# A change to a kernel

A Trainium2 kernel in Tile. Each change is traced through the code before it is run; then its result is given, and at the end why.

## The inputs

From the reference program:

~~~python
D_MODEL = 1024
BATCH = 1
SEQ = 256
DEPTH = 1
N_MEM = 256
EPS = 1e-6
MLSTM_HEADS = 4
MLSTM_HEAD_DIM = D_MODEL // MLSTM_HEADS
MLSTM_DIM = MLSTM_HEADS * MLSTM_HEAD_DIM
MLSTM_CHUNK = 128
CONV_WIDTH = 4
SGU_GROUPS = 8
SGU_GROUP_DIM = D_MODEL // SGU_GROUPS
SGU_DIM = SGU_GROUPS * SGU_GROUP_DIM
SGU_CHUNK = 128
N_BRANCH = 2
IN_WIDTHS = (2 * MLSTM_DIM, MLSTM_DIM, MLSTM_DIM, MLSTM_HEADS, MLSTM_HEADS, SGU_DIM, SGU_DIM, N_BRANCH * D_MODEL)
IN_DIM = sum(IN_WIDTHS)
SPLIT_POINTS = tuple(int(s) for s in np.cumsum(IN_WIDTHS)[:-1])
XATTN_HEADS = 4
XATTN_HEAD_DIM = D_MODEL // XATTN_HEADS
XATTN_DIM = XATTN_HEADS * XATTN_HEAD_DIM
MOE_GROUPS = 4
EXPERTS_PER_GROUP = 8
N_EXPERTS = MOE_GROUPS * EXPERTS_PER_GROUP
MOE_TOPK = 2
EXPERT_FF = D_MODEL // 2
MOE_BLOCK = 128
GRID_W = 64
CTX_LEN = 256
D_HYENA = 512
HYENA_ORDER = 2
FILTER_EMB = 33
FILTER_WIDTH = 64
FILTER_TARGET = 1e-2
FAST_DECAY_PCT = 0.3
SLOW_DECAY_PCT = 1.5
N_HEADS = 4
HEAD_DIM = 64
def setup_inputs(seed=0):
    out = dict(first_inputs(seed))
    for name, value in second_inputs(seed + 1).items():
        if name != "x":
            out[name + "_2"] = value
    return out
def setup_inputs(seed=0):
    import zlib
    import numpy as np
    out = dict(_drawn_inputs(seed))
    spreads = {}
    factors = {'norm_mix_g': 3.42,
     'b_gate': 8.0,
     'conv_b': 48.899,
     'mh_norm_g': 4.691,
     'sgu_norm_g': 5.064,
     'b_s': 4.104,
     'norm_x_g': 7.07,
     'norm_mem_g': 8.0,
     'b_rg': 64.0,
     'b_re': 37.744,
     'norm_f_g': 8.532,
     'b_ada_2': 3.325,
     'g_mix_post_2': 34.407,
     'g_ffn_pre_2': 2.725,
     'g_ffn_post_2': 36.074,
     'hy_conv_b_2': 28.69,
     'hy_f_b1_2': 18.183,
     'hy_f_b2_2': 19.125,
     'hy_f_b3_2': 4.639,
     'hy_f_freq_2': 25.343,
     'lambda_q1_2': 3.177,
     'lambda_k1_2': 170.824,
     'att_subln_g_2': 39.624,
     'norm_moe_g': 8.0,
     'w_rg': 3.051,
     'w_re': 3.004,
     'w1': 2.82,
     'g_mix_pre_2': 2.772,
     'hy_f_w1_2': 3.161,
     'hy_f_w2_2': 2.89,
     'hy_f_w3_2': 3.025,
     'lambda_q2_2': 8.0,
     'lambda_k2_2': 64.0}
    for name, (base, spread) in spreads.items():
        noise = np.random.default_rng([zlib.crc32(name.encode()), seed]).standard_normal(out[name].shape)
        drawn = base * np.exp(spread * noise) if base else spread * noise
        out[name] = __import__('jax').numpy.asarray(drawn.astype(out[name].dtype))
    for name, factor in factors.items():
        out[name] = (out[name] * factor).astype(out[name].dtype)
    return out
~~~

## The kernel

This version passes the check below. Parts that the changes do not touch are left out, as marked.

~~~python
import math
from contextlib import ExitStack
import numpy as np
import concourse.bass as bass
import concourse.tile as tile
from concourse import mybir
F32 = mybir.dt.float32
F32R = mybir.dt.float32r
BF16 = mybir.dt.bfloat16
I32 = mybir.dt.int32
AF = mybir.ActivationFunctionType
OP = mybir.AluOpType
AX = mybir.AxisListType
PSUM = bass.MemoryType.PSUM
P = 128
# ... lines 16 to 81 left out
def body(nc, tc, I, out, dbg=None):
    with ExitStack() as ctx:
        _body(nc, tc, I, out, ctx, dbg or {})
def _body(nc, tc, I, out, ctx, dbg):
    V, A, G, T = nc.vector, nc.scalar, nc.gpsimd, nc.tensor
    traced = []
    cst = ctx.enter_context(tc.tile_pool(name="cst", bufs=1))
    NA = 5
    wpA = ctx.enter_context(tc.tile_pool(name="wpA", bufs=NA))
    wk = ctx.enter_context(tc.tile_pool(name="wk", bufs=1))
# ... lines 92 to 103 left out
        return wk.tile(list(shape), dt, name=name, tag="xT" + g, bufs=2)
# ... lines 105 to 125 left out
    def wload(src, k, n):
        v = wtile(k, n)
        nc.sync.dma_start(v, src.rearrange("(k p) n -> p k n", p=P))
# ... lines 129 to 131 left out
    def bcast(pl, src, n, off=0, eng=None, name=None, **kw):
        t = pl.tile([P, n], F32, name=name or "bc", **kw)
        (eng or nc.gpsimd).dma_start(t, bass.AP(tensor=src.tensor, offset=src.offset + off, ap=[[0, P], [1, n]]))
        return t
    mixctx = ExitStack()
    wk.tile([P, 8], F32, name="home", tag="rs8", bufs=4)
# ... lines 138 to 140 left out
    wk.tile([P, 2, 2], F32, name="home", tag="ss4", bufs=2)
# ... lines 142 to 177 left out
    ident, ones = ca[:, 0:P], ca[:, P:2 * P]
    bif = bcast(cst, I["b_if"], 8, name="bif")
    after, pend, last = [], [], {}
# ... lines 181 to 189 left out
        return wk.tile([P, D], BF16, name="junk", tag="junk", bufs=1)
    def sumsq(src, name="ss"):
        ss = wk.tile([P, 2], F32, name=name, tag="ss", bufs=4)
        for t in range(2):
            A.activation(junk(), src[:, t, :], AF.Square, accum_out=ss[:, t:t + 1])
        return ss
    def hilo(hi, lo, src, sc=1.0):
        A.activation(hi, src, AF.Copy, scale=sc)
        V.scalar_tensor_tensor(lo, src, sc, f(hi), op0=OP.mult, op1=OP.subtract)
    def lo_of(lo, hi, src, g_, b):
        tb = wk.tile([P, S], F32, name="tb", tag="tb", bufs=1)[:, :lo.shape[1]]
        V.tensor_scalar(tb, src, g_, b, op0=OP.mult, op1=OP.add)
# ... lines 202 to 206 left out
    def rows_of(dst, gcol):
        for hf in range(2):
            p = smp("rbc")
            for k in range(4):
                T.matmul(p[:, k * P:(k + 1) * P], gcol[:, 4 * hf + k:4 * hf + k + 1].to_broadcast([P, P]), ident,
                         start=True, stop=True)
            V.tensor_copy(dst[:, hf * 512:(hf + 1) * 512], p)
    def tr4(nat, kk):
        p = tpp()
        for j in range(2):
            for t in range(2):
                T.transpose(p[:, j * S + t * P:j * S + (t + 1) * P], nat[:, t, (kk + j) * P:(kk + j + 1) * P], ident)
        return p.rearrange("p (k s) -> p k s", k=2)
    def tr_split(src, KB, gcol=None, sc=1.0, bcol=None, hl=None, name="t", g="A"):
        hi, lo = hl if hl else (xTt(name + "h", g), xTt(name + "l", g))
        for kk in range(0, KB, 2):
            pv = tr4(src, kk)
            if gcol is None:
                hilo(hi[:, kk:kk + 2, :], lo[:, kk:kk + 2, :], pv, sc)
                continue
            for j in range(2):
                k = kk + j
                if bcol is None:
                    hilo(hi[:, k, :], lo[:, k, :], pv[:, j, :], gcol[:, k:k + 1])
                else:
                    last["hi"] = A.activation(hi[:, k, :], pv[:, j, :], AF.Identity, bias=bcol[:, k:k + 1],
                                              scale=gcol[:, k:k + 1])
                    lo_of(lo[:, k, :], hi[:, k, :], pv[:, j, :], gcol[:, k:k + 1], bcol[:, k:k + 1])
        return hi, lo
    def split(w, n, place=None):
        if place:
            h, l = place()
        else:
            pl, nb = halves[0]
            halves.append(halves.pop(0))
            h = pl.tile([P, 512], F32R, name="wh", tag="wh", bufs=nb)
            l = pl.tile([P, 512], F32R, name="wl", tag="wl", bufs=nb)
        with tc.issue_after(last["sq"].ins) if "sq" in last else ExitStack():
            last["act"] = A.activation(h[:, :n], w, AF.Copy)
        last["dve"] = V.tensor_tensor(l[:, :n], w, f(h[:, :n]), op=OP.subtract)
        return h, l
    def dense(xh, xl, KB, ws, n, consume, ahead=None, tail=0):
        accs = [acc(), acc()]
        def products(k, t, h, l):
            s = slice(t * P, (t + 1) * P)
            p = accs[t][:, :n]
            T.matmul(p, xh[:, k, s], h[:, :n], start=k == 0, stop=False)
            T.matmul(p, xh[:, k, s], l[:, :n], start=False, stop=False)
            traced[:] = [T.matmul(p, xl[:, k, s], h[:, :n], start=False, stop=k == KB - 1)]
        held = []
        for k in range(KB):
            if ahead:
                ahead(k)
            held.append((k, split(ws[k // 4][:, k % 4, :], n)))
            if pend:
                pend.pop(0)()
            if k < KB - tail:
                for t in range(2):
                    products(k, t, *held[-1][1])
                held.pop()
            if k % 4 == 3 and after:
                after.pop(0)()
        for t in range(2):
            for k, hl in held:
                products(k, t, *hl)
            consume(t, accs[t][:, :n])
    def dense_T(xh, xl, KB, ws, n, consume, ahead=None):
        nb = n // P
        accs = [acc().rearrange("p (b s) -> p b s", b=2) for _ in range(0, nb, 2)]
        for k in range(KB):
            if ahead:
                ahead(k)
            h, l = split(ws[k // 4][:, k % 4, :], n)
            if pend:
                pend.pop(0)()
            for b in range(nb):
                s = slice(b * P, (b + 1) * P)
                p = accs[b // 2][:, b % 2, :]
                T.matmul(p, h[:, s], xh[:, k, :], start=k == 0 and b % 2 == 0, stop=False)
                T.matmul(p, h[:, s], xl[:, k, :], start=False, stop=False)
                T.matmul(p, l[:, s], xh[:, k, :], start=False, stop=k == KB - 1 and b in (nb - 1, b // 2 * 2 + 1))
            if k % 4 == 3 and after:
# ... lines 289 to 295 stand in the diff
            for k in range(8):
                sp[-1].append(split(ws[k // 4][:, k % 4, :], n, places[i_]))
# ... lines 298 to 309 stand in the diff
            if done:
                done(t)
    def in_pool(pl, bufs, n):
        def place():
            return [pl.tile([P, 512], F32R, name=nm, tag=nm, bufs=bufs) for nm in ("sh", "sl")]
        return [place] * n
    def tr_t(src, t, hi, lo, gcol, bcol):
        s = slice(t * P, (t + 1) * P)
# ... lines 318 to 324 stand in the diff
                A.activation(hi[:, k, s], pj, AF.Identity, bias=bcol[:, k:k + 1], scale=gcol[:, k:k + 1])
                lo_of(lo[:, k, s], hi[:, k, s], pj, gcol[:, k:k + 1], bcol[:, k:k + 1])
    def copy_to(dst, **kw):
        def c(t, p):
            A.activation(dst[:, t, :], p, AF.Copy, **{k: v[:, t:t + 1] for k, v in kw.items()})
        return c
    class pe_after:
        def __enter__(self):
            self.c = tc.issue_after(traced[-1].ins) if traced else ExitStack()
            return self.c.__enter__()
        def __exit__(self, *a):
            return self.c.__exit__(*a)
    mx = mixctx.enter_context(pool("mx"))
    halves[:] = [(wk, 4)] * 2 + [(mx, 2)]
    mx.tile([P, 16], F32, name="pad")
    def big(name, shape=(P, 2, D)):
        return mx.tile(list(shape), F32, name=name, tag="big", bufs=6)
    xh, xl = xm
    def x_hilo(k):
        hilo(xh[:, k, :], xl[:, k, :], xT0[:, k, :], col["norm_mix_g"][:, k:k + 1])
    for k in range(2):
        x_hilo(k)
    cbm = mx.tile([P, I["c_b"].shape[1]], F32, name="cbm")
    nc.sync.dma_start(cbm, I["c_b"])
    triu, maskT, maskN, sel127, nident = (cbm[:, k * P:(k + 1) * P] for k in range(5))
    rx = rsq(sumsq(x), 2, 1.0 / D, name="rx", pl=mx)
    rxh = mx.tile([P, 2], F32, name="rxh")
    V.tensor_scalar(rxh, rx, 0.5, None, op0=OP.mult)
    adac = cst.tile([P, 48, 2], F32, name="adac")
    mods = cst.tile([P, 7, 8], F32, name="mods")
    bada = col["b_ada_2"]
    def cond(pl, names):
        t = pl.tile([P, len(names), D], F32, name="cb")
        for i_, nm in enumerate(names):
            nc.gpsimd.dma_start(t[:, i_, :], bass.AP(tensor=I[nm].tensor, offset=I[nm].offset, ap=[[0, P], [1, D]]))
        return t
    def ada_steps(cb, n0, n1, k, tile_, ahead):
        w = {}
        ns = list(range(n0, n1, k))
        def load(i_):
            if i_ < len(ns):
                w[i_] = tile_()
                nc.gpsimd.dma_start(w[i_], I["l_waT"][ns[i_] * P:(ns[i_] + k) * P, :].rearrange("(k p) n -> p k n", p=P))
        def first():
            with tc.issue_after(last["act"].ins):
                A.activation(cb, cb, AF.Silu)
            with tc.issue_after(last["pool"].ins):
                for i_ in range(ahead):
                    load(i_)
        def step(i_):
            for b in range(k):
                n = ns[i_] + b
                for r_ in range(cb.shape[1]):
                    with tc.issue_after(last["dve"].ins):
                        V.scalar_tensor_tensor(junk(), w[i_][:, b, :], 1.0, cb[:, r_, :], op0=OP.mult, op1=OP.mult,
                                               accum_out=adac[:, n, r_:r_ + 1])
            load(i_ + ahead)
        return [first] + [lambda i_=i_: step(i_) for i_ in range(len(ns))]
    def make_mods():
        for r_ in range(2):
            V.tensor_tensor(adac[:, 0:16, r_], adac[:, 0:16, r_], bada[:, 0:16], op=OP.add)
            V.scalar_tensor_tensor(mods[:, r_, :], adac[:, 8:16, r_], 1.0, col["g_mix_pre_2"], op0=OP.add, op1=OP.mult)
            V.tensor_copy(mods[:, 5 + r_, :], adac[:, 0:8, r_])
    def make_mods2():
        V.tensor_tensor(adac[:, 16:40, 0], adac[:, 16:40, 0], bada[:, 16:40], op=OP.add)
        V.scalar_tensor_tensor(mods[:, 2, :], adac[:, 32:40, 0], 1.0, col["g_ffn_pre_2"], op0=OP.add, op1=OP.mult)
        V.tensor_tensor(mods[:, 3, :], adac[:, 16:24, 0], col["g_mix_post_2"], op=OP.mult)
    def make_mods3():
        V.tensor_tensor(adac[:, 40:48, 0], adac[:, 40:48, 0], bada[:, 40:48], op=OP.add)
        V.tensor_tensor(mods[:, 4, :], adac[:, 40:48, 0], col["g_ffn_post_2"], op=OP.mult)
    def none():
        pass
    with tc.issue_after(last["pool"].ins):
        cb = cond(mx, ("c_2", "c_ctx_2"))
    steps = ada_steps(cb, 0, 16, 1, lambda: wk.tile([P, 1, D], F32, name="waT", tag="xTB", bufs=2), 2)
    after += [none] * 5 + [steps[0], none]
    for i_ in range(1, 17, 2):
        after += [steps[i_], steps[i_ + 1], none]
    after.append(make_mods)
    cwc, cbc = col["conv_w"], col["conv_b"]
    rxr = mx.tile([P, S], F32, name="rxr")
    def row_of(dst, src):
        p = smp("row")
        for t in range(2):
            T.matmul(p[:, t * P:(t + 1) * P], src[:, t:t + 1].to_broadcast([P, P]), ident, start=True, stop=True)
        V.tensor_copy(dst, p[:, :S])
    def qk_chunk(ch):
# ... lines 412 to 428 left out
        dense_T(xh, xl, 8, wloads(w_in, ch * 512, 512) if ch else w_qk0, 512, c_qk,
# ... lines 430 to 432 left out
    def v_chunk(ch):
# ... lines 434 to 436 left out
        dense(xh, xl, 8, wloads(w_in, 2048 + ch * 512, 512), 512, c_v)
# ... lines 438 to 441 left out
    def gate_logits():
        pz = smp("pz")
        for k in range(8):
            T.matmul(pz[0:16, :S], whl[:, k, :], xh[:, k, :], start=k == 0, stop=False)
            T.matmul(pz[0:8, :S], whl[:, k, 0:8], xl[:, k, :], start=False, stop=k == 7)
# ... lines 447 to 449 left out
        for t in range(2):
            T.transpose(p[:, 16 * t:16 * t + 16], zT[:, t * P:(t + 1) * P], ident[0:16, 0:16])
# ... lines 452 to 471 left out
    sp = mx.tile([P, 2, 4], F32, name="sp")
    V.scalar_tensor_tensor(sp, zf, -1.0, zf, op0=OP.mult, op1=OP.max)
    A.activation(sp, sp, AF.Exp, scale=-1.0)
    A.activation(sp, sp, AF.Ln, bias=1.0)
    lf = mx.tile([P, 2, 4], F32, name="lf")
    V.scalar_tensor_tensor(lf, zf, 0.0, sp, op0=OP.min, op1=OP.subtract)
# ... lines 478 to 484 left out
    for c in range(2):
        pa = smp("pa")
        for h in range(4):
            T.matmul(pa[:, h * P:(h + 1) * P], a_[:, c, h:h + 1].to_broadcast([P, P]), ident, start=True, stop=True)
# ... lines 489 to 508 left out
    ws, iw = ex[:, 0, :], ex[:, 1, :]
# ... lines 510 to 531 left out
    for h in range(4):
        pk = tpp()
        for db in range(2):
            T.transpose(pk[:, db * P:(db + 1) * P], kT[:, 2 * h + db, 0:P], ident)
        kw = mx.tile([P, 256], F32, name="kw", tag="kw", bufs=2)
        V.tensor_scalar(kw, pk[:, :256], ws[:, h:h + 1], 1.0 / 16, op0=OP.mult, op1=OP.mult)
# ... lines 538 to 565 left out
    for base, dst in ((5128, vn), (4104, uu)):
        for ch in range(2):
            def c_g(t, p, ch=ch, dst=dst):
                A.activation(dst[:, t, ch * 512:(ch + 1) * 512], p, AF.Gelu_apprx_tanh, scale=rx[:, t:t + 1])
            dense(xh, xl, 8, wloads(w_in, base + ch * 512, 512), 512, c_g)
# ... lines 571 to 587 left out
    for ch in range(2):
# ... lines 589 to 593 left out
        dense(xh, xl, 8, wloads(w_in, 3072 + ch * 512, 512), 512, c_o)
    for br, dst in ((1, uu), (0, ya)):
        bg = bcast(mx, I["b_gate"], D, off=br * D, tag="gbc", bufs=2)
        for ch in range(2):
# ... lines 598 to 605 left out
            dense(xh, xl, 8, wloads(w_in, 6152 + br * D + ch * 512, 512), 512, c_gt)
# ... lines 607 to 611 left out
    kvctx = ExitStack()
    pp2 = kvctx.enter_context(pool("pp2", "right"))
    kTc, vc = pp2.tile([P, 4, S], F32, name="kTc"), pp2.tile([P, 2, 512], F32, name="vc")
    wbctx = ExitStack()
# ... lines 616 to 618 left out
    xactx = ExitStack()
# ... lines 620 to 650 left out
    for i_, c_ in enumerate((-1.0 / 16, 1.0 / 16)):
        G.tensor_scalar(sc1[:, i_, :], rx1, c_, None, op0=OP.mult)
    xh, xl = tr_split(x, 8, col["norm_x_g"], name="xx", g="B")
# ... lines 654 to 658 left out
    def queries(ch):
        def c_xq(i_, p):
            A.activation(qTx[:, 4 * ch + 2 * i_:4 * ch + 2 * i_ + 2, :], p, AF.Copy)
        dense_T(xh, xl, 8, W["w_xq", ch], 512, c_xq)
    def softmax(ch):
        for h in (2 * ch, 2 * ch + 1):
# ... lines 665 to 674 left out
            for t in range(2):
# ... lines 676 to 681 left out
                for mb in range(2):
                    T.transpose(p2[:, mb * S + t * P:mb * S + (t + 1) * P], pe[:, mb * P:(mb + 1) * P], ident)
# ... lines 684 to 712 left out
    for kk in range(0, 8, 2):
        pv = tr4(cx, kk)
        for j in range(2):
            k = kk + j
# ... lines 717 to 720 left out
    moctx = ExitStack()
# ... lines 722 to 738 left out
    def x_turn(kk):
        pv = tr4(x, kk)
        last["xma"] = A.activation(xmT[:, kk, :], pv[:, 0, :], AF.Copy, scale=g_moe[:, kk:kk + 1])
        last["xm"] = V.tensor_scalar(xmT[:, kk + 1, :], pv[:, 1, :], g_moe[:, kk + 1:kk + 2], None, op0=OP.mult)
# ... lines 743 to 745 left out
    def logits(hf):
        for k in range(4 * hf, 4 * hf + 4):
            for t in range(2):
                traced[:] = [T.matmul(lgp[:, 36 * t:36 * t + 36], xmT[:, k, t * P:(t + 1) * P], wr[:, k, :],
# ... lines 750 to 756 left out
    def ctx_k(n):
        for _ in range(min(n, len(kc_steps))):
            k, b = kc_steps.pop(0)
            traced[:] = [T.matmul(kc[b // 2][:, b % 2 * S:(b % 2 + 1) * S], wck[k // 4][:, k % 4, b * P:(b + 1) * P],
# ... lines 761 to 773 left out
    with pe_after():
# ... lines 775 to 779 left out
    with pe_after():
        for kk in (4, 6):
            x_turn(kk)
# ... lines 783 to 790 left out
    with pe_after():
        ctx_k(2)
    with pe_after():
# ... lines 794 to 800 left out
    def first_max(src, dst, desc, shape, name):
# ... lines 802 to 804 left out
        return m, [
            lambda: V.tensor_reduce(m, src, AX.X, OP.max),
            lambda: V.tensor_tensor(dst, src, m[tuple(ax)].to_broadcast([P] + shape), op=OP.is_equal),
# ... lines 808 to 821 left out
    for u, v in zip(s1, s0):
# ... lines 823 to 833 left out
    with pe_after():
        ctx_k(15)
    p = smp("pp")
    with pe_after():
        T.matmul(p[:, 0:32], striu, ea[:, 0, :], start=True, stop=True)
        T.matmul(p[:, 32:64], striu, ea[:, 1, :], start=True, stop=False)
        traced[:] = [T.matmul(p[:, 32:64], ones, ea[:, 0, :], start=False, stop=True)]
    with pe_after():
        T.matmul(p[:, 64:96], ones, ea[:, 0, :], start=True, stop=False)
        traced[:] = [T.matmul(p[:, 64:96], ones, ea[:, 1, :], start=False, stop=True)]
# ... lines 844 to 858 left out
    def gather(iot, d1, d2, xg, rs):
# ... lines 860 to 864 left out
        def block(k):
            p = (tpp if k % 2 else smp)("pxg")[:, :256]
            for t in range(2):
                for z_ in range(2):
                    traced[:] = [T.matmul(p, xn[z_][:, t, k * P:(k + 1) * P], hot[:, t, :], start=t + z_ == 0, stop=t + z_ == 2)]
            A.activation(xg[:, k, :], p, AF.Copy, scale=col["l_gmoe"][:, k:k + 1])
        def norms():
            p = smp("prs")
            for q in range(2):
                for t in range(2):
                    traced[:] = [T.matmul(p[:, q:q + 1], f(hot[:, t, q * P:(q + 1) * P]), rxm[:, t:t + 1], start=t == 0, stop=t == 1)]
# ... lines 876 to 888 left out
    with pe_after():
        ctx_k(8)
    for st_ in steps:
        with pe_after():
            st_()
    with pe_after():
# ... lines 895 to 901 left out
    def ctx_v(wv, cT):
        pv = [acc("cv") for _ in range(2)]
        for k in range(4):
            for t in range(2):
                traced[:] = [T.matmul(pv[t], cT[:, k, t * P:(t + 1) * P], wv[:, k, :], start=k == 0, stop=k == 3)]
        return pv
    with tc.issue_after(first_hot.ins):
# ... lines 909 to 916 left out
        for k, m in enumerate((m1a, m2a)):
# ... lines 918 to 928 left out
    def bc_rows(dst, src):
        p = smp("prow")
        for k in range(2):
            for t in range(2):
                traced[:] = [T.matmul(p[:, k * S + t * P:k * S + (t + 1) * P], src[:, k, t:t + 1].to_broadcast([P, P]), ident,
                            start=True, stop=True)]
        V.tensor_copy(dst, p.rearrange("p (k s) -> p k s", k=2))
    def combine(rw, sid, po, rs, done=None, parts=False):
# ... lines 937 to 945 left out
        hl = [None, None]
        def cut(hf):
            hl[hf] = [wk.tile([P, 512], F32R, name=n_, tag=g_, bufs=4) for n_, g_ in (("oth", "wh"), ("otl", "wl"))]
            hilo(*hl[hf], po[hf], gs[:, 0:1])
        def add(t, hf):
            p = smp("py") if t == 0 else tpp("py")
            for z_ in range(2):
                traced[:] = [T.matmul(p, ET[:, t * P:(t + 1) * P], hl[hf][z_], start=z_ == 0, stop=z_ == 1)]
            xs = x[:, t, hf * 512:(hf + 1) * 512]
            V.tensor_tensor(xs, p, xs, op=OP.add)
            if done:
                done(t, hf, xs)
# ... lines 958 to 975 left out
    def overflow(n_over):
        with tc.If(n_over > 0):
            octx = ExitStack()
# ... lines 979 to 999 left out
            for k, e in enumerate(Ek):
# ... lines 1001 to 1010 left out
            with tc.For_i(0, n_over, 1):
# ... lines 1012 to 1020 left out
                sgs = [wk.tile([P, 512], F32, name="osg%d" % st, tag="wh", bufs=4) for st in range(2)]
                hps = [[acc("oh%d%d" % (q, st)) for st in range(2)] for q in range(2)]
                for q, nm in enumerate(("w1", "w3")):
# ... lines 1024 to 1028 left out
                ohT = [wk.tile([P, 2, S], F32, name="ohT%d" % q, tag="wh", bufs=4) for q in range(2)]
                for st in range(2):
# ... lines 1031 to 1033 left out
                    for q in range(4):
                        traced[:] = [T.transpose(p[:, q * P:(q + 1) * P], sgs[st][:, q * P:(q + 1) * P], ident)]
# ... lines 1036 to 1055 left out
    pre = ExitStack()
    late = {}
    lam = cst.tile([P, 1], F32, name="lam")
    def lambdas():
# ... lines 1060 to 1065 left out
        traced[:] = [T.matmul(p[:, 0:1], ones[0:1, :], ls[:, 0:1], start=True, stop=True)]
        V.tensor_copy(lam, p[:, 0:1])
    def filters():
# ... lines 1069 to 1073 left out
        wc = late["wc"] = ExitStack()
# ... lines 1075 to 1079 left out
        fctx = late["fctx"] = ExitStack()
# ... lines 1081 to 1104 left out
        def inverse():
            hilo(*dfs, dft)
            for ri in range(2):
                p = tpp()
                for fb_ in range(2):
                    for t in range(2):
                        traced[:] = [T.transpose(p[:, fb_ * S + t * P:fb_ * S + (t + 1) * P], dft[:, ri, t, fb_ * P:(fb_ + 1) * P], ident)]
                A.activation(inv[:, ri], p.rearrange("p (b s) -> p b s", b=2), AF.Copy, scale=(1 - 2 * ri) / 256.0)
        def f1():
            p = smp("f1")
            traced[:] = [T.matmul(p[0:64, :S], w1, zT, start=True, stop=True)]
            h1 = st["h1"] = fp.tile([64, S], F32, name="fh1")
            sin_of(h1, p[0:64, :S], fb[:, 0:1], fb[:, 2:3])
        def f2():
            p = smp("f2")
            traced[:] = [T.matmul(p[0:64, :S], w2, st["h1"], start=True, stop=True)]
# ... lines 1121 to 1123 left out
        def f3(n):
# ... lines 1125 to 1127 left out
            for t in range(2):
                for d_ in range(2):
                    p = smp("f3")
                    traced[:] = [T.matmul(p, st["h2"][:, t * P:(t + 1) * P], w3[:, d_ * 512:(d_ + 1) * 512], start=True, stop=True)]
# ... lines 1132 to 1136 left out
            st["src"] = (sm_, hh[:, 1])
        def fH(n, ri):
            src = st["src"][ri]
            for fb_ in range(2):
                p = smp("fH")
                for t in range(2):
                    traced[:] = [T.matmul(p, dft[:, ri, t, fb_ * P:(fb_ + 1) * P], src[:, t, :], start=t == 0, stop=t == 1 and ri == 1)]
                if ri == 0:
                    for k in range(4):
                        traced[:] = [T.matmul(p[:, k * P:(k + 1) * P], col["hy_bias_2"][:, 4 * n + k:4 * n + k + 1].to_broadcast([P, P]),
                                    ident, start=False, stop=k == 3)]
                A.activation(Hf[:, n, ri, fb_, :], p, AF.Copy)
        for at, g_ in zip(((9, 1), (9, 2), (10, 1), (10, 2), (11, 1), (11, 2), (12, 1), (13, 1)),
# ... lines 1150 to 1168 left out
    def first_load(nm, e, kb, tag):
        src = erows(nm, e, kb * 4, 4)
        if tag == "xg":
            v = mo.tile([P, 4, 512], F32, name="w0", tag="xg", bufs=2)
            ts = [v[:, k, :] for k in range(4)]
            nc.sync.dma_start(v, src)
        else:
            ts = [wk.tile([P, 512], F32, name="w0", tag=tag, bufs=4) for k in range(4)]
            for k in range(4):
                nc.sync.dma_start(ts[k], src[:, k, :])
        early[nm, e, kb] = ts
    def norm_part(t, hf, xs):
# ... lines 1181 to 1187 left out
        for i_, v in enumerate((xs, xr)):
# ... lines 1189 to 1206 left out
    def up(j, nm, hps, kbs):
        s0 = (j % 2) * P
        for kb in kbs:
            we = [eload(nm, 2 * j + e, kb, 4, 512) for e in range(2)]
            for k in range(4):
                for e in range(2):
                    traced[:] = [T.matmul(hps[64 * e:64 * e + 64, :], xgs[j][0][:, 4 * kb + k, s0 + 64 * e:s0 + 64 * e + 64], we[e][k],
# ... lines 1214 to 1220 left out
    def turn(sg):
        p = tpp()
        for q in range(4):
            traced[:] = [T.transpose(p[:, q * P:(q + 1) * P], sg[:, q * P:(q + 1) * P], ident)]
# ... lines 1225 to 1227 left out
    def down(j, hT):
        po = [acc("po0"), acc("po1")]
        for kb in range(2):
            we = [eload("w2", 2 * j + e, kb, 2, 1024) for e in range(2)]
            for q in range(2):
                for hf in range(2):
                    for e in range(2):
                        traced[:] = [T.matmul(po[hf][64 * e:64 * e + 64, :], hT[:, 2 * kb + q, 64 * e:64 * e + 64],
                                    we[e][q][:, hf * 512:(hf + 1) * 512], start=kb + q == 0, stop=kb + q == 2)]
        return po
    def down_last(j, hT, done):
# ... lines 1239 to 1245 left out
        give = combine(rows[:, 0], slotc[:, j:j + 1], po, norm_of(j), done, parts=True)
        for hf, k0 in ((0, 0), (0, 2), (1, 0), (1, 2)):
            with pe_after():
                for k in range(k0, k0 + 2):
                    for e in range(2):
                        traced[:] = [T.matmul(po[hf][64 * e:64 * e + 64, :], hT[:, k, 64 * e:64 * e + 64],
                                    we[k // 2][e][:, k % 2, hf * 512:(hf + 1) * 512], start=k == 0, stop=k == 3)]
            if hf:
                with pe_after():
# ... lines 1255 to 1259 left out
    def after_down(j, po, done=None):
        with pe_after():
            combine(rows[:, 0], slotc[:, j:j + 1], po, norm_of(j), done)
    for j in range(NJ):
        if j == JO:
            with pe_after():
# ... lines 1266 to 1268 left out
            traced.clear()
            overflow(n_over)
            traced.clear()
# ... lines 1272 to 1276 left out
        with pe_after():
# ... lines 1278 to 1282 left out
        if hT is not None:
            with pe_after():
                po = down(j - 1, hT)
        if (j, 1) in hooks:
            with pe_after():
                hooks[j, 1]()
        h3 = acc("hw3")
        with pe_after():
            up(j, "w3", h3, (0, 1))
        V.tensor_tensor(by_row(sg, 4), by_row(sg, 4), in_block(h3, 4), op=OP.mult)
        if j == 0:
            lambdas()
            n_over = nc.values_load(novi[0:1, 0:1], min_val=0, max_val=7)
            with pe_after():
# ... lines 1297 to 1300 left out
        with pe_after():
            gather_some(4)
        if j == 4:
            wv = ctx_v_load(0)
            with pe_after():
                for t, p in enumerate(ctx_v(wv, cxT[:, 0:4, :])):
                    A.activation(vc[:, t, :], p, AF.Copy)
        if (j, 2) in hooks:
            with pe_after():
                hooks[j, 2]()
        with pe_after():
# ... lines 1312 to 1314 left out
    with pe_after():
# ... lines 1316 to 1332 left out
    xh, xl = tr_split(xs2, 8, mods[:, 0, :], bcol=mods[:, 5, :], name="x2", g="B")
# ... lines 1334 to 1342 left out
    hyctx = ExitStack()
# ... lines 1344 to 1349 left out
    steps = ada_steps(cb2, 16, 40, 1, lambda: hy.tile([P, 1, D], F32, name="waT", tag="waT", bufs=2), 2)
# ... lines 1351 to 1353 left out
    for ch in range(3):
# ... lines 1355 to 1361 left out
        dense_T(xh, xl, 8, wloads(w_in2, ch * 512, 512), 512, c_h)
# ... lines 1363 to 1365 left out
    for n in range(2):
        znh, znl = u4("znh", F32R), u4("znl", F32R)
        for t in range(2):
            p = tpp()
            for b in range(4):
                T.transpose(p[:, b * P:(b + 1) * P], zt[:, b, t * P:(t + 1) * P], ident)
# ... lines 1372 to 1390 left out
        for b2 in range(2):
            p = smp("iy")
            for j in range(2):
                b = 2 * b2 + j
                for q, yy in enumerate((Yr, Yi)):
# ... lines 1396 to 1408 left out
    for ch in range(2):
        nat = hy.tile([P, 2, 512], F32, name="qk2", tag="nat", bufs=1)
        dense(xh, xl, 8, wloads(w_in2, 1536 + ch * 512, 512), 512, copy_to(nat))
# ... lines 1412 to 1422 left out
        for kk in (0, 2):
            p = tr4(nat, kk)
            A.activation((qT2, kTn)[ch][:, kk:kk + 2, :], p, AF.Copy)
    aT6 = hy.tile([P, 6, 4, P], F32, name="aT6", tag="parts", bufs=1)
    aTs = [aT6[:, i_] for i_ in range(6)] + [hy.tile([P, 4, P], F32, name="aT%d" % i_) for i_ in range(2)]
    def softmaxes(t, h):
# ... lines 1429 to 1431 left out
        for j, kk in enumerate((kTn, kTc)):
            for i_ in range(2):
                r = slice(64 * i_, 64 * i_ + 64)
                T.matmul(ps_[i_][:, j * S:(j + 1) * S], qT2[r, h, t * P:(t + 1) * P], kk[r, h, :], start=True, stop=True)
# ... lines 1436 to 1444 left out
        for mb in range(4):
            T.transpose(p[:, mb * P:(mb + 1) * P], pe[:, 0, mb * P:(mb + 1) * P], ident)
        A.activation(aTs[4 * t + h], p.rearrange("p (m s) -> p m s", m=4), AF.Copy)
    for t in range(2):
        for h in range(4):
            softmaxes(t, h)
        if after:
            after.pop(0)()
    dense(xh, xl, 8, wloads(w_in2, 2560, 512), 512, copy_to(vn2))
    gts = [xTt("gts%d" % br, "A", F32) for br in range(2)]
    def gate(br, ch):
        def c_g2(i_, p):
            A.activation(gts[br][:, 4 * ch + 2 * i_:4 * ch + 2 * i_ + 2, :], p, AF.Tanh, scale=0.5)
        dense_T(xh, xl, 8, wloads(w_in2, 3072 + br * D + ch * 512, 512), 512, c_g2)
    gate(0, 0)
    oo = u4("oo")
    for t in range(2):
        po = acc("pao")
        for h in range(4):
            for mb in range(4):
                T.matmul(po[:, h * P:(h + 1) * P], aTs[4 * t + h][:, mb, :], (vn2, vc)[mb // 2][:, mb % 2, h * P:(h + 1) * P],
                         start=mb == 0, stop=mb == 3)
        V.tensor_scalar(oo[:, t, :], po, -2.0 ** 65, 2.0 ** 65, op0=OP.max, op1=OP.min)
        for h in range(4):
            A.activation(junk()[:, :P], oo[:, t, h * P:(h + 1) * P], AF.Square, scale=2.0 ** -40,
                         accum_out=os_[:, 4 * t + h:4 * t + h + 1])
    V.tensor_scalar(om, os_, 2.0 ** 48, None, op0=OP.is_lt)
    V.tensor_scalar(os_, os_, 2.0 ** 48 - 2.0 ** 24, None, op0=OP.min)
    r = rsq(os_, 8, 2.0 ** 73)
    V.tensor_tensor(r, r, om, op=OP.mult)
    for t in range(2):
        for h in range(4):
            o_ = oo[:, t, h * P:(h + 1) * P]
            V.tensor_scalar(o_, o_, r[:, 4 * t + h:4 * t + h + 1], None, op0=OP.mult)
    sub4 = hy.tile([P, 4], F32, name="sub4")
    V.tensor_scalar(sub4, col["att_subln_g_2"].to_broadcast([P, 4]), 1.0 - 0.2, None, op0=OP.mult)
    gate(0, 1)
    oh, ol = tr_split(oo, 4, sub4, hl=(u4("o2h", F32R, (P, 4, S)), u4("o2l", F32R, (P, 4, S))))
    gate(1, 0)
    gate(1, 1)
    mh2, ml2 = xTt("mx2h", "B"), xTt("mx2l", "B")
    for br, (bh, bl, wn) in enumerate(((z2h, z2l, "w_hy_up_2"), (oh, ol, "w_att_up_2"))):
        for ch in range(2):
            def c_up2(i_, p, ch=ch, br=br):
                s = slice(4 * ch + 2 * i_, 4 * ch + 2 * i_ + 2)
                g0, g_ = gts[0][:, s, :], gts[br][:, s, :]
                V.scalar_tensor_tensor(g_, g_, 1.0, p, op0=OP.add, op1=OP.mult)
                if br:
                    V.tensor_tensor(g_, g0, g_, op=OP.add)
                    hilo(mh2[:, s, :], ml2[:, s, :], g_, 0.5)
            dense_T(bh, bl, 4, wloads(I[wn][0], ch * 512, 512, KB=4), 512, c_up2)
    while after:
        after.pop(0)()
    hyctx.close()
    halves[:] = [(wk, 4)]
    pre.close()
    kvctx.close()
    set_ring([wpA] * NA)
    t2ctx = ExitStack()
    tp2 = t2ctx.enter_context(pool("t2"))
    def post(gcol):
        gb = tp2.tile([P, D], F32, name="gb", tag="bc", bufs=1)
        spread(gb, gcol)
        ys = [tp2.tile([P, D], F32, name="py", tag="py", bufs=2) for t in range(2)]
        ss = wk.tile([P, 2, 2], F32, name="ss4", tag="ss4", bufs=2)
        def use(ch):
            def c_p(t, p):
                A.activation(junk()[:, :512], p, AF.Square, accum_out=ss[:, t, ch:ch + 1])
                s = slice(ch * 512, (ch + 1) * 512)
                V.tensor_tensor(ys[t][:, s], p, gb[:, s], op=OP.mult)
            return c_p
        def add(t, n=D):
            s2 = wk.tile([P, 1], F32, name="s2", tag="ss", bufs=4)
            V.tensor_tensor(s2, ss[:, t, 0:1], ss[:, t, 1:2], op=OP.add)
            r = rsq(s2, 1, 1.0 / D)
            for s in (slice(c, c + n) for c in range(0, D, n)):
                V.scalar_tensor_tensor(x[:, t, s], ys[t][:, s], r, x[:, t, s], op0=OP.mult, op1=OP.add)
                yield s
        return use, add, ys
    use, add, ys = post(mods[:, 3, :])
    xh, xl = xTt("xfh", "A"), xTt("xfl", "A")
    def ffn_in(t):
        list(add(t))
        ss = wk.tile([P, 1], F32, name="ssf", tag="ss", bufs=4)
# ... lines 1529 to 1539 stand in the diff
    cb3 = cond(ff, ("c_2",))
    after += [none] * 3
    for st_ in ada_steps(cb3, 40, 48, 1, lambda: ff.tile([P, 1, D], F32, name="waT", tag="waT", bufs=1), 1):
        after += [st_, none]
    after.append(make_mods3)
    NK = DFF // P
    fh = ff.tile([P, NK, S], F32R, name="fh")
    fl = ff.tile([P, NK, S], F32R, name="fl")
    for c0 in range(0, DFF, 512):
        n = min(512, DFF - c0)
        sgt = ff.tile([P, 2, 512], F32, name="sgt", tag="sgt", bufs=2)
        def c_sg(t, p, sgt=sgt):
            A.activation(sgt[:, t, :p.shape[1]], p, AF.Silu)
        def c_up(t, p, sgt=sgt):
# ... lines 1554 to 1560 stand in the diff
            continue
        sT = sgt.rearrange("p t (b s) -> p (t b) s", b=2)
        def c_sgT(i_, p):
            A.activation(sT[:, 2 * i_:2 * i_ + 2, :], p, AF.Silu)
        def c_upT(i_, p):
            u = sT[:, 2 * i_:2 * i_ + 2, :]
            k = c0 // P + 2 * i_
            V.tensor_tensor(u, p, u, op=OP.mult)
            hilo(fh[:, k:k + 2, :], fl[:, k:k + 2, :], u)
        dense_T(xh, xl, 8, wg, n, c_sgT)
        dense_T(xh, xl, 8, wu, n, c_upT)
    while after:
        after.pop(0)()
    use, add, ys = post(mods[:, 4, :])
    for ch in range(2):
        dense(fh, fl, NK, wloads(I["w_ffn_down_2"][0], ch * 512, 512, KB=NK), 512, use(ch), tail=4 * ch)
    for t in range(2):
        for s in add(t, 512):
            nc.sync.dma_start(out[0, t * P:(t + 1) * P, s], x[:, t, s])
    t2ctx.close()
_INS = ["x", "mem", "norm_mix_g", "w_in", "b_gate", "b_if", "conv_w", "conv_b", "mh_norm_g", "sgu_norm_g", "w_s", "b_s",
        "w_out", "norm_x_g", "norm_mem_g", "w_xq", "w_xkv", "w_xo", "norm_moe_g", "w_rg", "b_rg", "w_re", "b_re", "w1",
        "w3", "w2", "norm_f_g", "c_2", "ctx_2", "c_ctx_2", "w_ada_2", "b_ada_2", "g_mix_pre_2", "g_mix_post_2",
        "g_ffn_pre_2", "g_ffn_post_2", "w_in_2", "hy_conv_w_2", "hy_conv_b_2", "hy_f_w1_2", "hy_f_b1_2", "hy_f_w2_2",
        "hy_f_b2_2", "hy_f_w3_2", "hy_f_b3_2", "hy_f_freq_2", "hy_bias_2", "lambda_q1_2", "lambda_k1_2", "lambda_q2_2",
        "lambda_k2_2", "att_subln_g_2", "w_hy_up_2", "w_att_up_2", "w_out_2", "w_ffn_gate_2", "w_ffn_up_2",
        "w_ffn_down_2"]
def kernel(**inputs):
    import concourse.bacc as _bacc
    from concourse.bass_utils import run_bass_kernel_spmd as _run
    nc = _bacc.Bacc("TRN2", target_bir_lowering=False, num_devices=1, dynamic_dma_scratch_size=8192)
    arrays, args = {}, {}
    for name, a in layout({n: inputs[n] for n in _INS}).items():
        arrays[f"in_{name}_dram"] = a
        args[name] = nc.dram_tensor(f"in_{name}_dram", a.shape, mybir.dt.from_np(a.dtype), kind="ExternalInput").ap()
    out = nc.dram_tensor("out_0_dram", (1, S, D), F32, kind="ExternalOutput").ap()
    with tile.TileContext(nc) as tc:
        body(nc, tc, args, out)
    r = _run(nc, [arrays], core_ids=[0])
    return r.results[0]["out_0_dram"]
~~~

## The check

Each version is built for the chip and then run in the instruction-level simulator with its race detector on. The run must end, and the outputs must be finite and agree with the reference within bounds. A version can fail by a data race, a semaphore race, a deadlock, NaN or inf, wrong values, a read of memory that it has not written, or a refusal by the build. The simulator fills memory that was never written with NaN and refuses most reads of bytes that still belong to an earlier tile. Tile gives a tile its slot at its first write; tiles of one tag take their slots in the order in which the code first writes them, while other ready work may be reordered; a deadlock over slots is found when the kernel is built.

## Change 1, to the kernel above

~~~diff
--- before.py
+++ after.py
@@ -289,7 +289,7 @@
                 after.pop(0)()
         for i, p in enumerate(accs):
             consume(i, p[:, :min(2, nb - 2 * i), :])
-    def dense_tm(xh, xl, chunks, places, done=None):
+    def dense_tm(xh, xl, chunks, places, done=None, amid=None):
         sp, i_ = [], 0
         for ws, n, _ in chunks:
             sp.append([])
@@ -298,12 +298,16 @@
                 i_ += 1
         for t in range(2):
             s = slice(t * P, (t + 1) * P)
-            for (ws, n, consume), hl in zip(chunks, sp):
+            for ci, ((ws, n, consume), hl) in enumerate(zip(chunks, sp)):
                 p = acc()[:, :n]
                 for k, (h, l) in enumerate(hl):
-                    T.matmul(p, xh[:, k, s], h[:, :n], start=k == 0, stop=False)
-                    T.matmul(p, xh[:, k, s], l[:, :n], start=False, stop=False)
-                    T.matmul(p, xl[:, k, s], h[:, :n], start=False, stop=k == 7)
+                    if (ci, k) == (len(chunks) - 1, 4) and amid and t in amid:
+                        with pe_after():
+                            amid[t]()
+                    with pe_after() if done else ExitStack():
+                        T.matmul(p, xh[:, k, s], h[:, :n], start=k == 0, stop=False)
+                        T.matmul(p, xh[:, k, s], l[:, :n], start=False, stop=False)
+                        traced[:] = [T.matmul(p, xl[:, k, s], h[:, :n], start=False, stop=k == 7)]
                     if k % 4 == 3 and after:
                         after.pop(0)()
                 consume(t, p)
@@ -318,7 +322,7 @@
         for kk in (0, 4):
             p = tpp()
             for j in range(4):
-                T.transpose(p[:, j * P:(j + 1) * P], src[:, (kk + j) * P:(kk + j + 1) * P], ident)
+                traced[:] = [T.transpose(p[:, j * P:(j + 1) * P], src[:, (kk + j) * P:(kk + j + 1) * P], ident)]
             for j in range(4):
                 k = kk + j
                 pj = p[:, j * P:(j + 1) * P]
@@ -1529,11 +1533,12 @@
         A.activation(junk(), x[:, t, :], AF.Square, accum_out=ss)
         r = rsq(ss, 1, 1.0 / D)
         V.tensor_scalar(ys[t], x[:, t, :], r, None, op0=OP.mult)
+    def ffn_turn(t):
         tr_t(ys[t], t, xh, xl, mods[:, 2, :], adac[:, 24:32, 0])
     spctx = ExitStack()
     sp = spctx.enter_context(pool("sp"))
     dense_tm(mh2, ml2, [(wloads(I["w_out_2"][0], ch * 512, 512), 512, use(ch)) for ch in range(2)],
-             [None] * 4 + in_pool(sp, 12, 12), done=ffn_in)
+             [None] * 4 + in_pool(sp, 12, 12), done=ffn_in, amid={1: lambda: ffn_turn(0)})
     tap("x4", x)
     spctx.close()
     ff = t2ctx.enter_context(pool("ff"))
@@ -1554,7 +1559,8 @@
             V.tensor_tensor(sgt[:, t, :p.shape[1]], p, sgt[:, t, :p.shape[1]], op=OP.mult)
         wg, wu = wloads(I["w_ffn_gate_2"][0], c0, n), wloads(I["w_ffn_up_2"][0], c0, n)
         if c0 == 0:
-            dense_tm(xh, xl, [(wg, n, c_sg), (wu, n, c_up)], [None] * 4 + in_pool(ff, 10, 10) + [None] * 2)
+            dense_tm(xh, xl, [(wg, n, c_sg), (wu, n, c_up)], [None] * 4 + in_pool(ff, 10, 10) + [None] * 2,
+                     amid={0: lambda: ffn_turn(1)})
             for kk in range(0, n // P, 2):
                 k = c0 // P + kk
                 hilo(fh[:, k:k + 2, :], fl[:, k:k + 2, :], tr4(sgt, kk))
~~~

### Trace

1. The diff, hunk by hunk.
 - Hunk 1: `dense_tm` gains `amid=None`.
 - Hunk 2: the chunk loop gets an index `ci`. At the last chunk, k=4, `amid[t]()` runs inside `pe_after()`. Each matmul triple runs inside `pe_after()` if `done` is set, and the third matmul is recorded in `traced`. Touches TensorE order and `acc()` banks.
 - Hunk 3: `tr_t` records its transposes (PSUM from `tpp()`) in `traced`.
 - Hunk 4: `ffn_in` loses its `tr_t` call, which moves to `ffn_turn(t)`. The `w_out_2` call passes `amid={1: ffn_turn(0)}`.
 - Hunk 5: the first gate/up call passes `amid={0: ffn_turn(1)}` and no `done`.

2. Python names. `with pe_after() if done else ExitStack():` parses as a conditional expression giving one context manager. `class pe_after` stands further down in `_body`, but before the two printed calls, and is looked up only at call time. `amid and t in amid` is safe for None. In the first call len(chunks)=2, so the hook fires at ci=1, k=4, t=1. In the second it fires at ci=1, k=4, t=0. Each fires once.

3. Which `xh`, `xl`, `ys` does `ffn_turn` see? It is a closure over `_body`'s variables, not over `dense_tm`'s parameters. `xh, xl = xTt("xfh", "A"), xTt("xfl", "A")` is the last rebinding printed before both uses. `use, add, ys = post(mods[:, 4, :])` rebinds `ys` only after the whole gate/up loop. Both turns therefore read the first `ys`. The lambdas carry constants 0 and 1. Closed.

4. Are all bytes written before they are read? First call, t=0: chunks 0 and 1 are consumed into `ys[0]`, then `done(0)` runs `ffn_in(0)`, whose `V.tensor_scalar(ys[t], x[:, t, :], r, ...)` fills all 1024 columns. At t=1, ci=1, k=4, `ffn_turn(0)` reads `ys[0]`, writing `xh[:, k, 0:128]` and `xl` for k 0..7. `done(1)` then fills `ys[1]`. Second call, t=0, reads `xh[:, k, 0:128]`: present. At ci=1, k=4, `ffn_turn(1)` writes columns 128:256. The first code that reads those is t=1, ci=0, k=0, traced later. No read precedes its writer. The remaining `dense_T(xh, xl, ...)` calls follow both.

5. Does `use(1)` at t=1 overwrite something `ffn_turn(0)` reads? It writes `ys[1][:, s]`, the other tile of tag "py", bufs=2. No third "py" tile exists until the second `post`, whose tiles come after all readers. `ys` lives in `tp2`, which stays open across `spctx.close()`, so `ffn_turn(1)` after the close is sound: it touches `tp2`, `wk` tiles, `tpp` and `mods`/`adac` only.

6. `adac[:, 24:32, 0]` is now read while `after` entries run. Those steps come from `ada_steps(cb3, 40, 48, ...)` and write `adac[:, n, 0]` with n 40..47, disjoint from 24..31. `mods[:, 2, :]` is not written by `make_mods3`, which writes `mods[:, 4, :]`. Closed.

7. First call: can the forced TensorE order lock? There are 16 splits with `[None] * 4 + in_pool(sp, 12, 12)`: four pairs in `wk` (bufs 4 after `halves[:] = [(wk, 4)]`) and twelve in `sp`. Every split has its own slot, so no split waits for a matmul of this call. Order: t0c0 k0..7, t0c1 k0..7, t1c0 k0..7, t1c1 k0..3, eight transposes, t1c1 k4..7. The data input `ys[0]` of the transposes comes from t=0's sums through `ffn_in(0)`, all before. The destinations wait for the "xTA" slots held by `gts`, whose last readers are in `c_up2`, earlier code. The first edge goes to the `traced` entry left by an earlier `dense` (the `vn2` one), also earlier. No cycle.

8. Second call: 16 splits with `[None] * 4 + in_pool(ff, 10, 10) + [None] * 2`. Indices 0..3 are in `wk`, 4..13 in `ff`, 14 and 15 in `wk` again. Splits 14 and 15 are chunk 1, k=6 and 7, and need the slots of splits 0 and 1. Those are released only after t1c0 k0 and k1. Yet t0c1 k6 in code stands before t1c0 k0. Does the change close this into a cycle?

9. Follow it. Needed chain: t0c1 k6 ← split 14 ← release of split 0 ← t1c0 k0 ← `xh[:, 0, 128:256]` ← transposes of `ffn_turn(1)` ← (new edge) `traced[-1]`. At the hook, `traced[-1]` is the third matmul of t0c1 k=3, since the hook runs before k=4's triple. That matmul needs split 11, in `ff`, with a fresh slot. So the transposes depend on nothing beyond split 11. The triples themselves get no edge: `done` is None, so `ExitStack()` is used. Then t1c0 k0, k1 may be issued ahead of t0c1 k6, as ready work may be. Had the hook stood at k≥7, or had `done` been passed, the cycle would be real. Here it is open.

10. Other edges that might close it: `ffn_turn(1)`'s ScalarE and VectorE work stands in code after splits 14 and 15 but receives no edge, because `issue_after` adds edges only on the engine of its instruction, TensorE. `lo_of` uses tag "tb", bufs=1, whose earlier users are finished ones. `first` of `ada_steps` is popped at t0c1 k7 (after three `none`), with an edge to `last["act"]`, split 15: it waits, but nothing in the chain waits for it. `step` writes `junk()` on VectorE after `last["dve"]`; the junk user of `ffn_in(1)` is earlier. `tpp` tiles: the two of `ffn_turn(1)` come before those of `tr4(sgt, kk)`, whose inputs are later. Closed.

11. Accumulator slots: t1c0 needs an `acc` bank while t0c1 is still open. The pool lines are left out, but the number of live groups and their first-write order is the same as before; `ffn_turn` takes none from `acc()`.

12. PSUM hazards: the hook's transposes land between k=3 and k=4 of an open sum. The Trainium skill, on PSUM, says a start flag clears the bits of its own bank over the quadrants written. The transposes write a `tpp` tile, and two live tiles never share a bank, so the open sum in `acc` keeps its bits. Its k=4 triple has `start=False` and adds. ScalarE and VectorE reading `p` of `tpp` are semaphore-ordered by the tile tracking.

13. Operands: no new instruction form. The transposes keep the same `ys[t]` input, 128×128 blocks, and `ident`. Arithmetic and the order of k in each sum are unchanged. No tile is added, so no space sum is due.

14. Callers of `dense_tm` or `tr_t` in left-out lines, if any, would also see the `pe_after` edges when they pass `done`. With all splits in own slots that is code order as in step 7; whether such a caller recycles slots cannot be seen.

15. Weighing. The riskiest place is the slot recycling of splits 14 and 15 against the new edge on `ffn_turn(1)`. It is closed by `(ci, k) == (len(chunks) - 1, 4)` lying before k=6 together with `if done else ExitStack()`. Data order, banks and closures hold. The forecast is a pass, with a small remainder for a deadlock in an unseen caller.

Verdict before the run: it passes the check (chance of passing: 88 in 100).

### Result

The version passed the check. It also gave the right result on a Trainium2 chip.

## Why change 1 passed

A near version deadlocked:

~~~text
DeadlockException: Deadlock detected!
Tile wh_9425 (needed by I-9427, InstActivation from kernel.py::245) is waiting for a slot of tag 'wh' (without tag= or offset=, a tile's tag is its name) of pool 'wk' (bufs=4); all of that tag's slots are held by wh_9369, wh_9373, wh_9377, wh_9381.
Tile waT_9557 (needed by I-9558, InstDMACopy from kernel.py::371) is waiting for a slot of tag 'waT' (without tag= or offset=, a tile's tag is its name) of pool 'ff' (bufs=1); all of that tag's slots are held by waT_9527.
[cut]
~~~

From that version to this one:

~~~diff
--- before.py
+++ after.py
@@ -305,5 +305,5 @@
                         with pe_after():
                             amid[t]()
-                    with pe_after():
+                    with pe_after() if done else ExitStack():
                         T.matmul(p, xh[:, k, s], h[:, :n], start=k == 0, stop=False)
                         T.matmul(p, xh[:, k, s], l[:, :n], start=False, stop=False)
~~~

The easiest place to break is the first gate/up `dense_tm` call. Its places are `[None] * 4 + in_pool(ff, 10, 10) + [None] * 2`, so splits 0 to 3 and then 14 and 15 draw on tag "wh" in `wk`, which has 4 buffers. Split 14 (chunk 1, k=6) can be written only once split 0 is released, and split 0's last reader is the t=1, chunk 0, k=0 triple. That triple must therefore be free to issue before t=0, chunk 1, k=6. `with pe_after() if done else ExitStack():` leaves it free, because this call passes no `done`.

The near version wrote `with pe_after():` for every triple. Each triple then followed the one before it on TensorE, and the cycle closed: k=6 of t=0, split 14, release of split 0, k=0 of t=1, k=6 of t=0. The message fits: `wh_9425` waits while `wh_9369`, `wh_9373`, `wh_9377` and `wh_9381` hold all four slots. The names advance by 4 per split, and 9369 + 14 × 4 = 9425, which is very likely split 14. The `waT` line is likely a follow-on wait.

The hook adds an edge too, but at k=4 it points at the k=3 triple, which needs only split 11 in `ff`. The deciding rule is Tile's, that a slot is freed only after its tile's last access; the code's tags show which splits share the slots, and the message which tiles held them.

The trace in hindsight. The forecast was right. Step 9 decided it, after step 8 set out the recycling: it named `ExitStack()` as what leaves the t=1 triples free, and said the cycle "would be real" had `done` been passed. The near run shows that cycle. Its other variant, a hook at k≥7, is not run.

Step 5 is false in a detail: "it touches `tp2`, `wk` tiles, `tpp` and `mods`/`adac` only". The transposes in `ffn_turn` also read `ident`, a slice of `ca`; nothing breaks by it.

Steps 11 and 12 rest on the left-out pool lines behind `acc()` and `tpp()`, and step 14 on possible unseen callers. The passing build and run settle those doubts for this version, and the chip result was right as well.

To carry over. When a change orders matmuls that were free to be reordered, list which operand tiles reuse slots within the same call, and check that no reader which frees a slot is forced behind the matmul that needs the refilled slot.
